# A change to a kernel

A Trainium2 kernel in raw Bass. Each change is traced through the code before it is run; then its result is given, and at the end why.

## The inputs

From the reference program:

~~~python
D_MODEL = 1024
BATCH = 1
SEQ = 1024
DEPTH = 2
DEC_BATCH = 1
DEC_SEQ = 64
PAST_LEN = 256
CHUNK = 64
N_MIXERS = 2
N_LRU_LAYERS = (DEPTH + 1) // 2
N_RWKV_LAYERS = DEPTH // 2
LRU_WIDTH = D_MODEL
LRU_BLOCKS = 8
LRU_BLOCK_DIM = LRU_WIDTH // LRU_BLOCKS
LRU_CONV = 4
LRU_C = 8.0
RWKV_HEAD = 64
RWKV_HEADS = D_MODEL // RWKV_HEAD
DECAY_LORA = 64
AAA_LORA = 64
GATE_LORA = 128
D_FF = 3 * D_MODEL
FFN_CONV = 3
RMS_EPS = 1e-6
GN_EPS = 64e-5
kernel_name = 'hybrid_rglru_rwkv7_convffn_stream_step'
~~~

The reference program's inputs, by name, type and shape:

~~~text
x_prompt: float32 [1, 1024, 1024]
x_sample: float32 [1, 64, 1024]
state_lru_conv: float32 [1, 1, 3, 1024]
state_lru_h: float32 [1, 1, 1024]
state_rwkv_shift: float32 [1, 1, 1024]
state_rwkv_wkv: float32 [1, 1, 16, 64, 64]
state_ffn_conv: float32 [2, 1, 2, 6144]
norm_mix: float32 [2, 1024]
norm_ffn: float32 [2, 1024]
norm_final: float32 [1024]
lru_w_x: float32 [1, 1024, 1024]
lru_b_x: float32 [1, 1024]
lru_w_y: float32 [1, 1024, 1024]
lru_b_y: float32 [1, 1024]
lru_conv_w: float32 [1, 4, 1024]
lru_conv_b: float32 [1, 1024]
lru_ga_w: float32 [1, 8, 128, 128]
lru_ga_b: float32 [1, 8, 128]
lru_gx_w: float32 [1, 8, 128, 128]
lru_gx_b: float32 [1, 8, 128]
lru_lambda: float32 [1, 1024]
lru_w_out: float32 [1, 1024, 1024]
lru_b_out: float32 [1, 1024]
rw_mu: float32 [1, 6, 1024]
rw_w_r: float32 [1, 1024, 1024]
rw_w_k: float32 [1, 1024, 1024]
rw_w_v: float32 [1, 1024, 1024]
rw_w_o: float32 [1, 1024, 1024]
rw_w0: float32 [1, 1024]
rw_w1: float32 [1, 1024, 64]
rw_w2: float32 [1, 64, 1024]
rw_a0: float32 [1, 1024]
rw_a1: float32 [1, 1024, 64]
rw_a2: float32 [1, 64, 1024]
rw_g1: float32 [1, 1024, 128]
rw_g2: float32 [1, 128, 1024]
rw_k_k: float32 [1, 1024]
rw_k_a: float32 [1, 1024]
rw_r_k: float32 [1, 16, 64]
rw_ln_w: float32 [1, 1024]
rw_ln_b: float32 [1, 1024]
ffn_w_up: float32 [2, 1024, 6144]
ffn_conv_w: float32 [2, 3, 6144]
ffn_conv_b: float32 [2, 6144]
ffn_w_down: float32 [2, 3072, 1024]
~~~

## The kernel

This version passes the check below. Parts that the changes do not touch are left out, as marked.

~~~python
from contextlib import ExitStack
import numpy as np
import concourse.bass as bass
from concourse import mybir
ALU = mybir.AluOpType
ACT = mybir.ActivationFunctionType
F32 = mybir.dt.float32
F32R = mybir.dt.float32r
P = 128
D = 1024
KT = D // P
SEQ, DEC = 1024, 64
# ... lines 13 to 20 left out
CHUNK = 64
NCH = (SEQ + DEC) // CHUNK
PACK = NCH * CHUNK
SUMW = PACK // 4
HEADS = 2
# ... lines 26 to 28 left out
BATCHES = [(0, 6), (6, 12), (12, 17)]
NB = len(BATCHES)
JOBS = KT * NB
BW = 6 * CHUNK
LEVELS = 6
MB_ALL = 4 * (LEVELS - 2) + 2
# ... lines 35 to 50 left out
C_IST = C_LV + LEVELS * CHUNK
C_SCAN = C_IST + CHUNK
C_END = C_SCAN + BW
# ... lines 54 to 58 left out
    def at(self, name, n):
        unit = 16 if name.startswith("dma_") else 1
        n += name in PRIMED
        assert n > 0, name
        per = self.per.get(name, 0) if self.turn is not None else 0
        return self.sems[name], self.turn * (unit * per) + unit * n if per else unit * n
    def next(self, name, k=1):
        self.n[name] = self.n.get(name, 0) + k
        return self.at(name, self.n[name])
# ... lines 68 to 98 left out
H_FINAL = 6 * KT
ALONE = 3 * KT
def lows(name, rows):
    both = (rows - ALONE) // 2
# ... lines 103 to 108 stand in the diff
def groups(b, size):
    a, z = BATCHES[b]
    return [(c, min(c + size, z)) for c in range(a, z, size)]
def build(nc, io):
    ctx = ExitStack()
    with ctx:
        base = -(-nc.sbuf_base // 64) * 64
        def at(name, shape, offset, dt=F32):
            return nc.alloc_sbuf_tensor_at(name, [P] + shape, dt, offset=base + offset)
# ... lines 118 to 148 left out
        PRIME = at("PRIME", [len(PRIMED), 2], o); o += 64
        assert o + base <= nc.sbuf_usable_end, (o + base, nc.sbuf_usable_end)
        o = h_at
        AR = at("AR", [NCH, 2, CHUNK], o); o += NCH * 512
# ... lines 153 to 159 stand in the diff
        M = at("M", [6, CHUNK], o); o += BW * 4
        B = at("B", [6, CHUNK], o); o += BW * 4
        NN = at("NN", [2, 6, CHUNK], o); o += 2 * BW * 4
# ... lines 163 to 169 stand in the diff
        Z2 = at("Z2", [NCH, CHUNK + 1], o); o += NCH * (CHUNK + 1) * 4
        assert o <= t_at
        o = t_at
        LW = at("LW", [PACK], o); o += PACK * 4
# ... lines 174 to 178 left out
        X2 = at("X2", [PACK], o); o += PACK * 4
# ... lines 180 to 183 left out
        LV = at("LV", [LEVELS, CHUNK], o); o += LEVELS * CHUNK * 4
        IST = at("IST", [CHUNK], o); o += CHUNK * 4
        SCAN = at("SCAN", [BW], o); o += BW * 4
# ... lines 187 to 191 left out
        PS = ctx.enter_context(nc.psum_tensor("PS", [P, 8, 512], F32))
        ACC = [PS[:, 0:3, 0:CW], PS[:, 3:6, 0:CW]]
        PAIR = PS[:, 3:5, :].rearrange("p b c -> p (b c)")
        names = """dma_w0 dma_w1 dma_const dma_x0 dma_x1 dma_x2 dma_x3 dma_x4 dma_x5 dma_x6 dma_x7 dma_gw0 dma_gw1 dma_fp0 dma_fp1 dma_fs0 dma_fs1
            dma_spill0 dma_spill1 dma_spill2 dma_lr0 dma_lr1 dma_lr2 dma_lr3 dma_lr4 dma_in0 dma_in1 dma_in2 dma_pq0 dma_pq1 dma_pq2 dma_pair dma_sin dma_const2 dma_state
            dma_m0 dma_m1 dma_m2 dma_load0 dma_load1 dma_load2 dma_load3
            dma_y0 dma_y1 dma_st
# ... lines 199 to 205 stand in the diff
        sems = {n: ctx.enter_context(nc.semaphore(n)) for n in names}
        def vec(name, k):
            c = VAT[name] + k
            return V[:, c:c + 1]
        ONES, MG = CO[:, 0:P], CO[:, C_MG:C_MG + P]
        HALF = [slice(0, CHUNK), slice(CHUNK, P)]
# ... lines 212 to 223 left out
        def chunks(t):
            return t.rearrange("p (n c) -> p n c", c=CHUNK)
# ... lines 226 to 232 left out
        def _(sp):
# ... lines 234 to 302 left out
            for tile, a, b in ((LV[:, :, :].rearrange("p l c -> p (l c)"), C_LV, C_IST),
                               (IST[:, :], C_IST, C_SCAN), (SCAN[:, :], C_SCAN, C_END)):
# ... lines 305 to 309 left out
                if z > SEQ:
                    sp.dma_start(tile[:, SEQ:z], src[:, SAMPLE:COLS]).then_inc(*t.made(event))
            def interval(job):
# ... lines 313 to 319 stand in the diff
                if 0 <= job < JOBS:
                    f, b = divmod(job, NB)
                    if job:
# ... lines 323 to 326 left out
                if job >= 1:
# ... lines 328 to 331 left out
                    if b == NB - 1:
                        sp.wait_ge(*t.next("k_s", NCH))
# ... lines 334 to 368 left out
        def _(act):
            t = Tally(act, sems)
            def run(out, in_, func, event, bias=0.0, scale=1.0, n=None, own=True):
                if own and t.latest:
                    act.wait_ge(*t.own())
                act.activation(out, in_, func, bias=bias, scale=scale).then_inc(*t.made(event, n))
            def w_hi(n, ready):
# ... lines 376 to 380 left out
                run(WH[n % 2][:, :, :], RAW[n % 2][:, :, :], ACT.Copy, "w_hi")
# ... lines 382 to 384 left out
            def norm(m, source, n=None, weights=None):
# ... lines 386 to 395 left out
                if weights == "both":
                    w_hi(n, 0)
                if weights in ("both", "two"):
# ... lines 399 to 401 left out
            def h_hi(k, source="h_full", row=None):
                if source:
                    act.wait_ge(*t.next(source))
                run(HH[:, k, :], T[:, 4 + k % 4 if row is None else row, 0:COLS], ACT.Copy, "h_hi")
# ... lines 406 to 410 left out
            norm(0, lambda k: act.wait_ge(*t.at(f"dma_x{k}", 1)), 0, "both")
# ... lines 412 to 426 left out
            def p_hi(slot, src):
                act.wait_ge(*t.next("p_full"))
                run(PH[:, slot, :], src, ACT.Copy, "p_hi")
# ... lines 430 to 506 left out
            def mix_half():
                nonlocal halves
                if halves < len(MIXES) * KT:
# ... lines 510 to 520 left out
                    run(T[:, mix_row(halves), 0:COLS], HF[:, k, PAD:ROW], ACT.Copy, "mixhalf", scale=DV[:, j, k:k + 1])
# ... lines 522 to 532 left out
            for k in range(KT):
                act.wait_ge(*t.at("hf", 2 * k + 3))
                run(HS[:, k, :], HF[:, k, PAD - 2:ROW], ACT.Copy, "h_hi")
# ... lines 536 to 542 left out
            half_acc = lambda h: ACC[m % 2][HALF[h]]
            run(row3(lora)[HALF[0]], half_acc(0), ACT.Tanh, "lora")
            run(row3(lora)[HALF[1]], half_acc(1), ACT.Copy, f"taken{m % 2}", n=m // 2 + 1)
            mix_hi(m + 1, KT - 1)
            evacuate(m + 1, row3(lora_g), ACT.Sigmoid)
            run(TR[:, 0, 0:COLS], lora, ACT.Copy, "lora_hi")
# ... lines 549 to 551 left out
            run(TR[:, 2, 0:COLS], lora_g, ACT.Copy, "lora_hi")
# ... lines 553 to 566 left out
            spill(m, 3, 0, ACT.Copy)
# ... lines 568 to 590 left out
            for f in range(KT):
                spill(m, 2, f, ACT.Copy)
# ... lines 593 to 597 left out
            for j in range(3, 6):
                for f in range(j == 3, KT):
# ... lines 600 to 602 left out
                    spill(m, j, f, ACT.Copy)
# ... lines 604 to 613 left out
            def interval(job):
                has_s, has_l, has_n = 0 <= job < JOBS, 0 <= job + 1 < JOBS, job >= 1
                has_p, has_k = 0 <= job + 2 < JOBS, job + 3 < JOBS
                a, z = BATCHES[job % NB]
                la, lz = BATCHES[(job + 1) % NB]
                pb = (job + 2) % NB
                pa, pz = BATCHES[pb]
                lo, hi = pa * CHUNK, pz * CHUNK
# ... lines 622 to 626 left out
                q, inv = job + 2, job + 1
                def bank(n, chunks_, half=slice(0, P)):
                    return PS[half, n, 0:chunks_ * CHUNK].rearrange("p (n c) -> p n c", c=CHUNK)
                def pair(n, s, half=slice(0, P)):
                    return PAIR[half, 0:n * P].rearrange("p (n s c) -> p n s c", s=2, c=CHUNK)[:, :, s, :]
                def turned(k):
                    if has_l:
                        act.wait_ge(*t.at("k_mb", MB_ALL * inv + (4 * k if k < LEVELS - 1 else MB_ALL)))
                        run(MT[:, la:lz, :], bank(5, lz - la), ACT.Copy, "k_mtc", own=False)
                def scaled_key():
                    if has_k:
                        act.wait_ge(*t.next(f"dma_in{kb}", 10 if kb == NB - 1 else 5))
                        run(X1[:, klo:khi], KK[:, klo:khi], ACT.Copy, "k_kk", scale=PP[:, kf, 0:1], own=False)
                def key_square():
# ... lines 641 to 651 stand in the diff
                        run(X2[:, klo:khi], X2[:, klo:khi], ACT.Ln, "k_ln", scale=float(2 ** LNS), own=False)
                def norm_exp():
                    if has_k:
                        act.wait_ge(*t.at("k_ln", job + 4))
                        run(X2[:, klo:khi], X2[:, klo:khi], ACT.Exp, "k_rn", scale=-0.5, bias=0.5 * LNS * float(np.log(2.0)), own=False)
                def solved_values():
                    if has_s:
                        act.wait_ge(*t.at("k_w", 2 * job + 2))
                        for h in range(HEADS):
                            run(UV[HALF[h], a:z, h, :], pair(z - a, 1, HALF[h]), ACT.Copy, "k_sae", own=False)
                def solved_keys():
                    if has_s:
                        act.wait_ge(*t.at("k_w", 2 * job + 2))
                        run(W[:, 0:z - a, :], pair(z - a, 0), ACT.Copy, "k_we", own=False)
                def decay_in():
                    if has_p:
                        act.wait_ge(*t.next("k_scan"))
                        run(Z2[:, pa:pz, 1:], chunks(Z1[:, lo:hi]), ACT.Exp, "k_ez2", scale=-DECAY, own=False)
                def growth():
                    if has_p:
                        act.wait_ge(*t.at("k_ez2", job + 3))
                        run(Z1[:, lo:hi], Z1[:, lo:hi], ACT.Exp, "k_ez1", scale=DECAY, own=False)
                def key_factor():
                    if has_p:
                        run(X3[:, lo:hi], AA[:, lo:hi], ACT.Identity, "k_ka", scale=PP[:, pf, 1:2], bias=PP[:, pf, 3:4], own=False)
# ... lines 677 to 685 left out
                def values():
                    if has_p:
                        act.wait_ge(*t.next("k_tv", 2))
                        for h in range(HEADS):
                            run(UV[HALF[1 - h], pa:pz, h, :], bank(3, pz - pa, HALF[1 - h]), ACT.Copy, "k_vt", own=False)
                def group_ln():
                    if has_n:
                        act.wait_ge(*t.next("s_var", 2))
                        run(q1, PS[:, 2, 0:(nz - na) * CHUNK], ACT.Ln, "k_gln", scale=1.0 / CHUNK, bias=GN_EPS, own=False)
                def group_exp():
                    if has_n:
                        act.wait_ge(*t.at("k_gln", job))
# ... lines 698 to 712 stand in the diff
                key_square()
                decay_in()
                centred_square()
# ... lines 716 to 721 left out
                group_exp()
                norm_exp()
                turned(3)
                affine()
# ... lines 726 to 731 stand in the diff
            w_hi(W_OUT, M_OUT)
            for k in range(KT):
                if k == 4:
                    act.wait_ge(*t.at("k_out", JOBS))
# ... lines 736 to 747 left out
        def _(pool):
            t = Tally(pool, sems)
            def rest(out, full, hi, wait, event):
# ... lines 751 to 753 left out
                pool.tensor_tensor(out, full, hi, ALU.subtract).then_inc(*t.made(event))
# ... lines 755 to 807 left out
            for q, parts in ((0, ((1, 0, CHUNK), (4, CHUNK, P))), (1, ((5, 0, P),))):
                pool.wait_ge(*t.at(f"dma_w{q}", W_PROJ // 2 + 1))
                for j, a, z in parts:
                    mu = V[:, VAT[f"mu{j}"]:VAT[f"mu{j}"] + KT].unsqueeze(2).to_broadcast([P, KT, z - a])
                    if t.latest:
                        pool.wait_ge(*t.own())
                    pool.tensor_tensor(by_mu(T[:, q, 0:D])[:, :, a:z], RAW[q][:, :, a:z], mu, ALU.mult).then_inc(*t.made("mu_part"))
# ... lines 815 to 836 left out
            def tt(out, x, y, op, event, own=True):
                if own and t.latest:
                    pool.wait_ge(*t.own())
                pool.tensor_tensor(out, x, y, op).then_inc(*t.made(event))
            def interval(job):
                has_l, has_p, has_n = 0 <= job + 1 < JOBS, 0 <= job + 2 < JOBS, job >= 1
                la, lz = BATCHES[(job + 1) % NB]
                pa, pz = BATCHES[(job + 2) % NB]
# ... lines 845 to 854 stand in the diff
                        pool.wait_ge(*t.next("k_ez2"))
                        tt(AR[:, pa:pz, 1, :], chunks(RR[:, lo:hi]), Z2[:, pa:pz, 1:], ALU.mult, "k_arr", own=False)
                def unit_key():
                    if has_p:
                        pool.wait_ge(*t.next("k_rn"))
                        tt(X1[:, lo:hi], X1[:, lo:hi], X2[:, lo:hi], ALU.mult, "k_kn", own=False)
                def taken_key():
                    if has_p:
                        pool.wait_ge(*t.at("k_kn", job + 3))
                        tt(X2[:, lo:hi], X1[:, lo:hi], AA[:, lo:hi], ALU.mult, "k_b", own=False)
                def grown_taken():
# ... lines 866 to 872 stand in the diff
                        pool.wait_ge(*t.next("k_k2"))
                        tt(BK[:, pa:pz, 1, :], chunks(KK[:, lo:hi]), chunks(Z1[:, lo:hi]), ALU.mult, "k_bk1", own=False)
                def normed():
                    if has_n:
                        pool.wait_ge(*t.next("k_grs"))
                        tt(flat(Y)[:, nlo:nhi], flat(Y)[:, nlo:nhi], Q1[:, nlo:nhi], ALU.mult, "k_pn", own=False)
                def with_bonus():
                    if has_n:
                        pool.wait_ge(*t.next("k_pt"))
                        tt(flat(Y)[:, nlo:nhi], flat(Y)[:, nlo:nhi], BON[:, nlo:nhi], ALU.add, "k_padd", own=False)
                def gated():
                    if has_n:
                        b = (job - 1) % NB
# ... lines 886 to 892 stand in the diff
                taken_key()
                grown_taken()
# ... lines 895 to 900 stand in the diff
            w_lo()
            for k in range(KT):
                if k == 4:
# ... lines 904 to 908 left out
        def _(pe):
# ... lines 910 to 1037 left out
            for f in range(KT):
                for q in range(2):
                    pe.wait_ge(*t.at(f"taken{(m + q) % 2}", (m + q) // 2))
                for i, (w, r) in enumerate(((WH[s], 0), (WH[s], 1), (WL[s], 0))):
                    for j in range(CH):
                        for q in range(2):
                            mm = pe.matmul(ACC[(m + q) % 2][:, j, :], w[HALF[q], f, :], TR[HALF[q], r, j * CW:(j + 1) * CW],
# ... lines 1045 to 1065 left out
            def interval(job):
                has_s, has_l, has_n = 0 <= job < JOBS, 0 <= job + 1 < JOBS, job >= 1
                has_p, has_k = 0 <= job + 2 < JOBS, job + 3 < JOBS
                f, b = divmod(job, NB)
                a, z = BATCHES[b]
                la, lz = BATCHES[(job + 1) % NB]
                pb = (job + 2) % NB
                pa, pz = BATCHES[pb]
# ... lines 1074 to 1076 left out
                inv = job + 1
                lm, mc = LEVELS - 2, LEVELS - 2
                def held(*counts):
                    for name, count in counts:
                        if count:
                            pe.wait_ge(*t.at(name, count))
                def mul(out, lhsT, rhs, event=None, first=True):
                    mm = pe.matmul(out, lhsT, rhs, start=first, stop=True, skip_group_check=True)
                    if event:
                        mm.then_inc(*t.made(event))
                def tile(bank, h, i, w=CHUNK):
                    return PS[HALF[h], bank, i * w:(i + 1) * w]
                def sums(src, event, reader, count):
# ... lines 1090 to 1093 left out
                    for h in range(HEADS):
                        mul(PS[HALF[h], 2, 0:src.shape[-1]], CO[HALF[h], C_BD + h * CHUNK:C_BD + (h + 1) * CHUNK],
                            src[HALF[h]], event)
                def key_squares():
                    if has_k:
                        held(("k_sq", job + 4))
                        sums(X2[:, ka * CHUNK:kz * CHUNK], "s_kk", "k_max", job + 4)
                def means():
                    if has_n:
                        held(("k_ys", job))
                        sums(flat(Y)[:, na * CHUNK:nz * CHUNK], "s_mean", "k_cent", job)
                def variances():
                    if has_n:
                        held(("k_csq", job))
                        sums(Q1[:, na * CHUNK:nz * CHUNK], "s_var", "k_gln", job)
                def bonus_sums():
                    if has_p:
# ... lines 1111 to 1134 stand in the diff
                    if has_l:
                        held(("k_mc", mc * inv + k - 1))
                    for i in range(6):
                        if has_s and a + i < z:
                            for h in range(HEADS):
                                mul(PAIR[HALF[h], i * P:(i + 1) * P], W[HALF[h], i, :], G[HALF[h], a + i, h, CHUNK:],
                                    "k_rp" if a + i == z - 1 else None)
                        if has_l and la + i < lz:
                            for h in range(HEADS):
                                mul(tile(6, 1 - h, i), G[HALF[h], la + i, h, 0:CHUNK], M[HALF[h], i, :],
                                    "k_lm" if la + i == lz - 1 else None)
                def fresh_state():
                    if not has_s:
                        return
                    held(("k_sae", 2 * job + 2), ("k_s", NCH * f + a))
                    for i in range(a, z):
                        for h in range(HEADS):
                            mul(tile(0, h, i - a), G[:, i, h, 2 * CHUNK:], UV[:, i, h, :], "k_q" if i == z - 1 else None, i == a)
                def fresh_out():
                    if not has_s:
                        return
                    held(("k_sae", 2 * job + 2), ("k_ys", job))
                    for i in range(a, z):
                        for h in range(HEADS):
                            mul(tile(1, h, i - a), UV[:, i, h, :], G[:, i, h, CHUNK:2 * CHUNK], None, i == a)
                def link(i):
                    c = a + i
                    if not has_s or c >= z or c == 0:
                        return
                    S = SIN if c == NCH - 1 else SS[(c - 1) % 2]
                    held(("k_s", NCH * f + c), *([("dma_sin", f + 1)] if c == NCH - 1 else []),
                         *([("k_pp", job + 1)] if i == 0 else []))
                    for h in range(HEADS):
                        mul(tile(0, h, i), PT[HALF[h], i, :], S[HALF[h], :], "k_ch", False)
                    if i == 0:
                        held(("k_rt", job + 1))
                    for h in range(HEADS):
                        mul(tile(1, h, i), S[HALF[h], :], RT[HALF[h], i, :], "k_y" if c == z - 1 else None, False)
# ... lines 1173 to 1179 stand in the diff
                            mul(tile(6, 1 - h, i - la), NN[p, 1, i - la, :], NN[p, 0, i - la, :], "k_nsq" if i == lz - 1 else None)
                def seed():
                    if not has_l:
                        return
                    held(("k_bx", inv + 1), ("k_nti", inv + 1), ("k_mc", mc * inv), ("k_mtc", (LEVELS - 1) * inv))
                    for i in range(la, lz):
                        end = "k_mb" if i == lz - 1 else None
                        for h in range(HEADS):
                            p = HALF[1 - h]
                            mul(tile(7, h, i - la), NI[p, i - la, :], B[p, i - la, :], end, i == la)
                        for h in range(HEADS):
                            p = HALF[1 - h]
                            mul(tile(5, 1 - h, i - la), B[p, i - la, :], NI[p, i - la, :], end, i == la)
                def left_times(k):
                    if not has_l:
                        return
                    held(("k_mc", mc * inv + k - 1))
                    for i in range(la, lz):
                        for h in range(HEADS):
                            mul(tile(6, 1 - h, i - la), G[HALF[h], i, h, 0:CHUNK], M[HALF[h], i - la, :],
                                "k_lm" if i == lz - 1 else None)
                def grow(k):
                    if not has_l:
                        return
                    held(("k_bm", lm * inv + k - 1), ("k_mtc", (LEVELS - 1) * inv + k - 1))
                    for i in range(la, lz):
                        end = "k_mb" if i == lz - 1 else None
                        if k < LEVELS - 1:
                            for h in range(HEADS):
# ... lines 1209 to 1232 stand in the diff
                                "k_tv" if i == pz - 1 else None)
                def key_turn():
                    if not has_p:
# ... lines 1236 to 1256 stand in the diff
                seed()
                fresh_state()
                moves_and_left(2)
                fresh_out()
# ... lines 1261 to 1270 left out
                bonus_sums()
                left_times(4)
                link(2)
                key_turn()
# ... lines 1275 to 1284 stand in the diff
            for name, n_ in (("k_gln", JOBS), ("k_s", KT * NCH), ("k_ys", JOBS), ("k_rt", JOBS), ("k_pp", JOBS)):
                pe.wait_ge(*t.at(name, n_))
            for f in range(KT):
                up(m, n, fresh=(f == 0))
# ... lines 1289 to 1295 left out
        def _(dve):
            t = Tally(dve, sems)
            def tt(out, a, b, op, event, n=None, own=True):
                if own and t.latest:
                    dve.wait_ge(*t.own())
                dve.tensor_tensor(out, a, b, op).then_inc(*t.made(event, n))
# ... lines 1302 to 1309 left out
            def copy(out, a, event, own=True):
                if own and t.latest:
                    dve.wait_ge(*t.own())
                dve.tensor_copy(out, a).then_inc(*t.made(event))
# ... lines 1314 to 1317 left out
            def add_squares(k):
                dve.wait_ge(*t.next("squared", 2 if k == 1 else 1))
                tt(T[:, 3, 0:COLS], T[:, 3, 0:COLS], T[:, 4 + k % 2, 0:COLS], ALU.add, "summed")
            def h_lo(q, row=None):
                dve.wait_ge(*t.at("h_hi", q + 1))
                k = q % KT
                tt(HL[:, k, :], T[:, 4 + k % 4 if row is None else row, 0:COLS], HH[:, k, :], ALU.subtract, "h_lo1")
            def h_rows(name, at):
                dve.wait_ge(*t.next("rstd"))
                for k in range(KT):
                    stt(T[:, 4 + k % 4, 0:COLS], X[:, k, :], vec(name, k), T[:, 2, 0:COLS], ALU.mult, ALU.mult, "h_full")
# ... lines 1329 to 1331 left out
            def conv(src, out, taps, bias, between=None):
                last = len(taps) - 1
                ts(out, src[:, PAD:ROW], taps[last], bias, ALU.mult, ALU.add, "tap")
                for j in range(last - 1, -1, -1):
# ... lines 1336 to 1338 left out
                    stt(out, src[:, PAD - back:ROW - back], taps[j], out, ALU.mult, ALU.add, "tap" if j else "conv")
            def take(m, d, bias=None):
                dve.wait_ge(*t.at("acc_ready", m + 1))
                x = row3(X[:, d, :])
                if bias is None:
                    tt(x, ACC[m % 2], x, ALU.add, f"taken{m % 2}", m // 2 + 1)
# ... lines 1345 to 1355 left out
            ts(DV[:, 0:6, :].rearrange("p a b -> p (a b)"), V[:, VAT["mu0"]:VAT["mu0"] + 6 * KT], -1.0, 1.0, ALU.mult, ALU.add, "pads")
# ... lines 1357 to 1362 left out
            tt(Z_, Z_, E_, ALU.mult, "pads")
            tt(W_, Z_, Z_, ALU.mult, "pads")
            ts(A_, W_, 1.0 / 15, None, ALU.mult, ALU.bypass, "pads")
            for c in (13, 11, 9, 7, 5, 3):
                stt(A_, A_, 1.0 / c, W_, ALU.add, ALU.mult, "pads")
            stt(A_, A_, 1.0, Z_, ALU.add, ALU.mult, "pads")
            stt(DV[:, 8, :], A_, 2.0, DV[:, 7, :], ALU.mult, ALU.add, "pads")
            ts(DV[:, 8, :], DV[:, 8, :], 4.0, None, ALU.mult, ALU.bypass, "pads")
            ts(DV[:, 12, :], DV[:, 8, :], -2.0, None, ALU.mult, ALU.bypass, "vprep")
# ... lines 1372 to 1377 left out
            def lru_conv(m, f):
                dve.wait_ge(*t.at(f"taken{m % 2}", m // 2 + 1))
                for j in range(3):
                    copy(UB[:, PAD + HIST - 2 + j:PAD + HIST - 1 + j], vec(f"lc{j}", f), "hist")
                copy(ST[:, f, 0:6].rearrange("p (s c) -> p s c", s=2), tails(UB[:, PAD:], 3), "kept")
                conv(UB, U[f % 2], [vec(f"cw{j}", f) for j in range(4)], vec("cb", f))
            def drive(m, f):
                dve.wait_ge(*t.at(f"taken{(m + 1) % 2}", (m + 1) // 2 + 1))
                tt(I, I, U[f % 2], ALU.mult, "post")
            def scale(f):
                dve.wait_ge(*t.next("root"))
                stt(S, R, 1.0, S, ALU.add, ALU.mult, "post")
                tt(S, S, I, ALU.mult, "post")
            def run_on(f):
                fill(R[:, HIST:SAMPLE], 0.0, "post")
                copy(S[:, HIST:SAMPLE], vec("h0", f), "post")
                if t.latest:
                    dve.wait_ge(*t.own())
                dve.tensor_tensor_scan(Q, R, S, 0.0, ALU.mult, ALU.add).then_inc(*t.made("post"))
            def gated(f):
                copy(ST[:, f, 6:8].rearrange("p (s c) -> p s c", s=2), tails(Q, 1), "kept")
                tt(S, Q, T[:, 2 + f % 2, 0:COLS], ALU.mult, "p_full")
# ... lines 1400 to 1425 left out
            def ffn(m, stored):
                def step(s, m):
# ... lines 1428 to 1431 left out
                    for j in range(2):
                        gate, val = T[:, 2 + 2 * j, 0:COLS], T[:, 3 + 2 * j, 0:COLS]
                        dve.wait_ge(*t.at("p_lo", t.n.get("p_full", 0) - 1))
                        for q, out in ((0, gate), (1, val)):
# ... lines 1436 to 1438 left out
                            copy(ub[:, PAD + HIST - 1:PAD + SAMPLE], v[:, 4:6], "hist")
                            copy(FS[b][:, 2 * j + q, :, :], tails(ub[:, PAD:], 2), "kept")
# ... lines 1441 to 1446 left out
                        tt(gate, gate, val, ALU.mult, "p_full")
# ... lines 1448 to 1466 left out
            def rest_of(k):
                dve.wait_ge(*t.at("h_hi", 2 * KT + k + 1))
                tt(HSL[:, k, :], HF[:, k, PAD - 2:ROW], HS[:, k, :], ALU.subtract, "h_lo1")
            dve.wait_ge(*t.next("rstd"))
            fill(HF[:, :, PAD - 2:PAD], 0.0, "hf")
            for k in range(KT):
                stt(HF[:, k, PAD:ROW], X[:, k, :], vec("mix1", k), T[:, 2, 0:COLS], ALU.mult, ALU.mult, "hf")
                copy(HF[:, k, PAD + HIST:PAD + SAMPLE], vec("shift", k), "hf")
# ... lines 1475 to 1478 left out
            copy(ST[:, :, 8:10], HF[:, :, PAD + SEQ - w:ROW].rearrange("p k (s c) -> p k s c", s=2)[:, :, :, w - 1], "hf")
            for i, (j, k) in enumerate((j, k) for j in MIXES for k in range(KT)):
                dve.wait_ge(*t.next("mixhalf"))
                tmp = T[:, mix_row(i), 0:COLS]
                stt(tmp, HF[:, k, PAD - 1:ROW - 1], vec(f"mu{j}", k), tmp, ALU.mult, ALU.add, "h_full")
# ... lines 1484 to 1499 left out
                        dve.wait_ge(*t.own())
                        dve.tensor_copy(row3(lora_row(q)), ACC[mq % 2]).then_inc(*t.made(f"taken{mq % 2}", mq // 2 + 1))
            dve.wait_ge(*t.at("dma_pair", 2 * KT))
# ... lines 1503 to 1508 stand in the diff
                f, b = divmod(job, NB)
                a, z = BATCHES[b]
                la, lz = BATCHES[(job + 1) % NB]
                pb = (job + 2) % NB
                pa, pz = BATCHES[pb]
                lo, hi = pa * CHUNK, pz * CHUNK
# ... lines 1515 to 1519 left out
                q, inv = job + 2, job + 1
                def bank(n, count):
                    return PS[:, n, 0:count * CHUNK].rearrange("p (n c) -> p n c", c=CHUNK)
                def pair(n, s):
                    return PAIR[:, 0:n * P].rearrange("p (n s c) -> p n s c", s=2, c=CHUNK)[:, :, s, :]
                def wide(x, count):
                    return x.unsqueeze(1).to_broadcast([P, count, CHUNK])
                def mask(k):
                    if has_l:
                        dve.wait_ge(*t.next("k_lm", 2))
                        tt(B[:, 0:lz - la, :], bank(6, lz - la), wide(LV[:, k, :], lz - la), ALU.mult, "k_bm", own=False)
                def grown(k):
                    if has_l:
                        dve.wait_ge(*t.at("k_mb", MB_ALL * inv + 4 * k))
                        copy(M[:, 0:lz - la, :], bank(7, lz - la), "k_mc", own=False)
# ... lines 1535 to 1542 stand in the diff
                        tt(B[:, 0:lz - la, :], bank(6, lz - la), wide(IST[:, :], lz - la), ALU.add, "k_bx", own=False)
                def floor():
                    if has_k:
                        dve.wait_ge(*t.next("s_kk", 2))
                        ts(X2[:, klo:khi], PS[:, 2, 0:khi - klo], 1e-24, None, ALU.max, ALU.bypass, "k_max", own=False)
                def scan():
                    if has_p:
                        dve.wait_ge(*t.next(f"dma_in{pb}", 10 if pb == NB - 1 else 5))
                        dve.tensor_tensor_scan(Z1[:, lo:hi], SCAN[:, 0:hi - lo], LW[:, lo:hi], 0.0,
                                               ALU.mult, ALU.add).then_inc(*t.made("k_scan"))
                def key():
                    if has_p:
                        dve.wait_ge(*t.next("k_ka"))
                        tt(KK[:, lo:hi], X3[:, lo:hi], KK[:, lo:hi], ALU.mult, "k_k2", own=False)
                def removal():
                    if has_p:
# ... lines 1559 to 1564 stand in the diff
                        stt(X3[:, lo:hi], RR[:, lo:hi], PP[:, pf, 2:3], KK[:, lo:hi], ALU.mult, ALU.mult, "k_prep", own=False)
                def bonus():
                    if has_p:
                        dve.wait_ge(*t.next("s_bon", 2))
                        if has_n:
                            dve.wait_ge(*t.next("k_padd"))
                        tt(BON[:, lo:hi], PS[:, 2, 0:hi - lo], VV[:, lo:hi], ALU.mult, "k_bonus", own=False)
# ... lines 1572 to 1578 stand in the diff
                           MG.unsqueeze(1).unsqueeze(1).to_broadcast([P, HEADS, n, P]), ALU.mult, "k_gm", own=False)
                def transfer():
                    if has_s:
                        dve.wait_ge(*t.at("k_rp", 2 * job + 2))
                        tt(PT[:, 0:z - a, :], pair(z - a, 1), wide(IST[:, :], z - a), ALU.add, "k_pp", own=False)
                def reading():
                    if has_s:
                        dve.wait_ge(*t.at("k_rp", 2 * job + 2))
                        tt(RT[:, 0:z - a, :], pair(z - a, 0), AR[:, a:z, 1, :], ALU.add, "k_rt", own=False)
                def state(i):
                    c = a + i
                    if not has_s or c >= z:
# ... lines 1591 to 1595 left out
                    if c == NCH - 2 and f:
                        dve.wait_ge(*t.at("dma_state", 2 * f))
                    out = SE[c - NCH + 2] if c >= NCH - 2 else SS[c % 2]
                    ts(out[:, :], PS[:, 0, i * CHUNK:(i + 1) * CHUNK], Z2[:, c, CHUNK:CHUNK + 1], None, ALU.mult, ALU.bypass, "k_s", own=False)
                def centred():
                    if has_n:
                        dve.wait_ge(*t.next("s_mean", 2))
                        stt(flat(Y)[:, ncols], PS[:, 2, 0:(nz - na) * CHUNK], -1.0 / CHUNK, flat(Y)[:, ncols],
                            ALU.mult, ALU.add, "k_cent", own=False)
# ... lines 1605 to 1608 left out
                centred()
                weighted()
                grown(1)
                removal()
# ... lines 1613 to 1618 stand in the diff
                mask(3)
                masked(0)
                grown(3)
                state(1)
# ... lines 1623 to 1633 left out
            dve.wait_ge(*t.at("k_bk1", JOBS))
# ... lines 1635 to 1649 left out
            for k in range(KT):
                stt(HF[:, k, PAD:ROW], X[:, k, :], vec("final", k), T[:, 2, 0:COLS], ALU.mult, ALU.mult, "h_full")
# ... lines 1652 to 1661 left out
def constants():
# ... lines 1663 to 1667 left out
    upto, before = s[:, None] <= s[None, :], s[:, None] < s[None, :]
# ... lines 1669 to 1673 left out
    for level in range(2, LEVELS):
# ... lines 1675 to 1678 left out
    c[:, C_SCAN:] = np.arange(BW)[None, :] % CHUNK != 0
    return c
def layout(a):
# ... lines 1682 to 1724 left out
    pair = np.stack([np.stack([w.reshape(KT, P) for w in ws], -1) for ws in (
        (f("rw_k_k")[0], f("rw_k_a")[0], f("rw_r_k")[0].reshape(-1), zero), (f("rw_ln_w")[0], f("rw_ln_b")[0], zero, zero))])
    wkv = f("state_rwkv_wkv")[0, 0].transpose(0, 2, 1).reshape(KT, P, CHUNK)
    return dict(weights=weights, vectors=vectors, consts=constants(), xT=xT.reshape(KT, P, COLS), gates=gates,
                ffn_vec=v, pair_vec=pair, wkv=wkv)
def outputs(r):
# ... lines 1731 to 1733 left out
    wkv = r["wkv_out"].reshape(2, 1, 1, KT * HEADS, CHUNK, CHUNK).transpose(0, 1, 2, 3, 5, 4)
# ... lines 1735 to 1749 left out
~~~

## The check

Each version is built for the chip and then run in the instruction-level simulator with its race detector on. The run must end, and the outputs must be finite and agree with the reference within bounds. A version can fail by a data race, a semaphore race, a deadlock, NaN or inf, wrong values, a read of memory that it has not written, or a refusal by the build. The simulator fills memory that was never written with NaN and refuses most reads of bytes that still belong to an earlier tile.

## Change 1, to the kernel above

~~~diff
--- before.py
+++ after.py
@@ -103,6 +103,7 @@
     return both + ALONE if name == "h_lo1" else both
 W_FFN1 = N_LRU
 SPILLS = [11, 10, 11]
+SLOTS = 4
 W_PROJ = W_FFN1 + N_FFN
 W_OUT = W_PROJ + N_PROJ
 W_FFN2 = W_OUT + N_OUT
@@ -153,7 +154,7 @@
         G = at("G", [NCH, HEADS, 3 * CHUNK], o); o += NCH * 1536
         MT = at("MT", [NCH, CHUNK], o); o += PACK * 4
         UV = at("UV", [NCH, HEADS, CHUNK], o); o += NCH * 512
-        RA = at("RA", [6, 2, CHUNK], o); o += 2 * BW * 4
+        RA = at("RA", [NCH, 2, CHUNK], o); o += NCH * 512
         W = at("W", [6, CHUNK], o); o += BW * 4
         RT = at("RT", [6, CHUNK], o); o += BW * 4
         PT = at("PT", [6, CHUNK], o); o += BW * 4
@@ -163,7 +164,7 @@
         NI = at("NI", [6, CHUNK], o); o += BW * 4
         assert o <= p_at
         o = p_at
-        BK = at("BK", [NCH, 2, CHUNK], o); o += NCH * 512
+        BK = at("BK", [NCH, SLOTS, CHUNK], o); o += NCH * SLOTS * CHUNK * 4
         Y = at("Y", [NCH, CHUNK], o); o += PACK * 4
         BON = at("BON", [PACK], o); o += PACK * 4
         Z1 = at("Z1", [PACK], o); o += PACK * 4
@@ -199,7 +200,7 @@
             w_hi w_lo acc_ready taken0 taken1 pads vprep absv hist kept tap conv gelu squared primed summed rstd
             h_full h_hi h_lo h_lo1 h_used mixhalf hf p_full p_hi p_lo tan root post
             lora lora_hi lora_lo lr_sig mu_w sh_hi sh_lo mu_part m_clear
-            k_kk k_sq s_kk k_max k_ln k_rn k_scan k_ones k_ez2 k_ez1 k_arr k_ar k_ka k_k2 k_prep k_kn k_bk1 k_b k_bk
+            k_kk k_sq s_kk k_max k_ln k_rn k_scan k_ones k_ez2 k_ez1 k_arr k_ar k_ka k_k2 k_prep k_kn k_bk1 k_b k_bk k_bkh k_eye k_n1 k_ra0
             s_bon k_bonus k_tv k_vt k_g k_gm k_tb k_bkt k_l0 k_nm k_nti k_nsq k_bx k_lm k_bm k_mb k_mc k_mtc k_om
             k_ra k_rae k_w k_we k_sae k_rp k_rt k_pp k_q k_ch k_s k_y k_ys
             s_mean k_cent k_csq s_var k_gln k_grs k_pn k_pt k_padd k_out""".split()
@@ -313,7 +314,7 @@
                 if job + 4 < JOBS:
                     f, b = divmod(job + 4, NB)
                     if job >= -1:
-                        sp.wait_ge(*t.at("k_g", 8 * (job + 2)))
+                        sp.wait_ge(*t.at("k_g", 4 * (job + 2)))
                         sp.wait_ge(*t.at("k_bonus", job + 2))
                     for tile, j in ((LW, 0), (KK, 4), (AA, 1), (RR, 3), (VV, 5)):
                         load(b, f, tile, j, f"dma_in{b}")
@@ -641,11 +642,14 @@
                     if has_k:
                         act.wait_ge(*t.at("k_kk", job + 4))
                         run(X2[:, klo:khi], X1[:, klo:khi], ACT.Square, "k_sq", own=False)
+                def turned_removal():
+                    if has_l:
+                        act.wait_ge(*t.next("k_l0", 2))
+                        run(RA[:, la:lz, 0, :], pair(lz - la, 1), ACT.Copy, "k_ra0", own=False)
                 def spread_out():
-                    if has_s:
-                        act.wait_ge(*t.next("k_ra", 4))
-                        run(RA[:, 0:z - a, :, :].rearrange("p n s c -> p s n c"),
-                            PS[:, 3:5, 0:(z - a) * CHUNK].rearrange("p s (n c) -> p s n c", c=CHUNK), ACT.Copy, "k_rae", own=False)
+                    if has_l:
+                        act.wait_ge(*t.next("k_ra", 2))
+                        run(RA[:, la:lz, 1, :], bank(7, lz - la), ACT.Copy, "k_rae", own=False)
                 def norm_ln():
                     if has_k:
                         act.wait_ge(*t.next("k_max"))
@@ -698,15 +702,15 @@
                         run(q1, q1, ACT.Exp, "k_grs", scale=-0.5, own=False)
                 def keys():
                     if has_p:
-                        act.wait_ge(*t.next("k_tb", 4))
+                        act.wait_ge(*t.next("k_tb", 2))
                         run(G[:, pa:pz, :, 2 * CHUNK:].rearrange("p n h c -> p h n c"),
                             PS[:, 3:5, 0:(pz - pa) * CHUNK].rearrange("p h (n c) -> p h n c", c=CHUNK), ACT.Copy, "k_bkt", own=False)
                 def outputs_y():
                     if has_s:
                         act.wait_ge(*t.next("k_y", 2))
                         run(Y[:, a:z, :], bank(1, z - a), ACT.Copy, "k_ys", own=False)
+                turned_removal()
                 key_factor()
-                spread_out()
                 scaled_key()
                 solved_keys()
                 solved_values()
@@ -726,6 +730,7 @@
                 keys()
                 turned(4)
                 outputs_y()
+                spread_out()
                 turned(5)
             for job in range(-3, JOBS + 1):
                 interval(job)
@@ -845,10 +850,23 @@
                 lo, hi = pa * CHUNK, pz * CHUNK
                 na, nz = BATCHES[(job - 1) % NB]
                 nlo, nhi = na * CHUNK, nz * CHUNK
+                def near_left():
+                    if has_p:
+                        n = pz - pa
+                        pool.wait_ge(*t.at("k_gm", 2 * job + 6))
+                        if has_l:
+                            pool.wait_ge(*t.at("k_nsq", 2 * job + 4))
+                            pool.wait_ge(*t.at("k_nti", job + 2))
+                        for h in range(HEADS):
+                            tt(NN[HALF[1 - h], 1, 0:n, :], G[HALF[h], pa:pz, h, 0:CHUNK],
+                               LV[HALF[h], 1, :].unsqueeze(1).to_broadcast([CHUNK, n, CHUNK]), ALU.mult, "k_n1", own=False)
                 def unit_plus():
-                    if has_l:
-                        pool.wait_ge(*t.next("k_nm"))
-                        tt(NI[:, 0:lz - la, :], NN[:, 1, 0:lz - la, :], IST[:, :].unsqueeze(1).to_broadcast([P, lz - la, CHUNK]),
+                    if has_p:
+                        n = pz - pa
+                        pool.wait_ge(*t.at("k_n1", 2 * job + 6))
+                        if has_l:
+                            pool.wait_ge(*t.at("k_mb", MB_ALL * (job + 1) + 4))
+                        tt(NI[:, 0:n, :], NN[:, 1, 0:n, :], IST[:, :].unsqueeze(1).to_broadcast([P, n, CHUNK]),
                            ALU.add, "k_nti", own=False)
                 def receptance():
                     if has_p:
@@ -866,7 +884,7 @@
                     if has_p:
                         pool.wait_ge(*t.at("k_ez1", job + 3))
                         pool.wait_ge(*t.at("k_b", job + 3))
-                        tt(BK[:, pa:pz, 0, :], chunks(X2[:, lo:hi]), chunks(Z1[:, lo:hi]), ALU.mult, "k_bk", own=False)
+                        tt(BK[HALF[0], pa:pz, 0, :], chunks(X2[HALF[0], lo:hi]), chunks(Z1[HALF[0], lo:hi]), ALU.mult, "k_bk", own=False)
                 def grown_key():
                     if has_p:
                         pool.wait_ge(*t.at("k_ez1", job + 3))
@@ -886,7 +904,6 @@
                         pool.wait_ge(*t.next(f"dma_pq{b}", 2 if b == NB - 1 else 1))
                         pool.wait_ge(*t.at("k_padd", job))
                         tt(GG[:, nlo:nhi], flat(Y)[:, nlo:nhi], GG[:, nlo:nhi], ALU.mult, "k_out", own=False)
-                unit_plus()
                 unit_key()
                 receptance()
                 grown_key()
@@ -895,6 +912,8 @@
                 normed()
                 with_bonus()
                 gated()
+                near_left()
+                unit_plus()
             for job in range(-3, JOBS + 1):
                 interval(job)
             t.latest = None
@@ -1111,24 +1130,21 @@
                         held(("k_prep", q + 1))
                         sums(X3[:, pa * CHUNK:pz * CHUNK], "s_bon", "k_bonus", q + 1)
                 def spread():
-                    if not has_s:
+                    if not has_l:
                         return
-                    if has_l:
-                        held(("k_nm", inv + 1))
-                    for i in range(a, z):
-                        end = "k_ra" if i == z - 1 else None
+                    held(("k_mc", mc * (inv + 1)), ("k_vt", 2 * inv + 2))
+                    for i in range(la, lz):
                         for h in range(HEADS):
-                            mul(tile(3, 1 - h, i - a), AR[HALF[h], i, 0, :], IST[HALF[h], :], end)
-                        for h in range(HEADS):
-                            mul(tile(4, 1 - h, i - a), G[HALF[1 - h], i, h, 0:CHUNK], UV[HALF[1 - h], i, h, :], end)
+                            mul(tile(7, 1 - h, i - la), G[HALF[1 - h], i, h, 0:CHUNK], UV[HALF[1 - h], i, h, :],
+                                "k_ra" if i == lz - 1 else None)
                 def solved():
                     if not has_s:
                         return
-                    held(("k_mtc", (LEVELS - 1) * (job + 1)), ("k_rae", job + 1))
+                    held(("k_mtc", (LEVELS - 1) * (job + 1)), ("k_rae", job + 1), *([("k_ra0", inv + 1)] if has_l else []))
                     for i in range(a, z):
                         for h in range(HEADS):
                             mul(PAIR[HALF[h], (i - a) * P:(i - a + 1) * P], MT[HALF[1 - h], i, :],
-                                RA[HALF[1 - h], i - a, :, :].rearrange("p s c -> p (s c)"), "k_w" if i == z - 1 else None)
+                                RA[HALF[1 - h], i, :, :].rearrange("p s c -> p (s c)"), "k_w" if i == z - 1 else None)
                 def moves_and_left(k):
                     if has_s:
                         held(("k_we", job + 1), ("k_sae", 2 * job + 2))
@@ -1173,7 +1189,7 @@
                 def powers():
                     if not has_l:
                         return
-                    held(("k_nm", inv + 1), ("k_bm", lm * inv))
+                    held(("k_nm", inv + 1), ("k_n1", 2 * inv + 2), ("k_bm", lm * inv))
                     for i in range(la, lz):
                         for h in range(HEADS):
                             p = HALF[1 - h]
@@ -1209,24 +1225,25 @@
                                 mul(tile(7, h, i - la), MT[HALF[1 - h], i, :], B[HALF[1 - h], i - la, :], end, False)
                         for h in range(HEADS):
                             mul(tile(5, 1 - h, i - la), B[HALF[1 - h], i - la, :], MT[HALF[1 - h], i, :], end, False)
+                def both(h, i):
+                    return BK[HALF[h], i, h:h + 2, :].rearrange("p s c -> p (s c)")
                 def products(g):
                     if not has_p:
                         return
                     ga, gz = groups(pb, 4)[g]
                     if g == 0:
-                        held(("k_bk", q + 1), ("k_bk1", q + 1), ("k_arr", q + 1), ("k_ar", q + 1), ("k_vt", 2 * q + 2),
+                        held(("k_bk", q + 1), ("k_bkh", q + 1), ("k_bk1", q + 1), ("k_arr", q + 1), ("k_ar", q + 1), ("k_vt", 2 * q + 2),
                              *([("k_pp", job + 1)] if has_s else []))
                     else:
                         held(("k_gm", 2 * q + 1))
                     for i in range(ga, gz):
-                        for s in range(2):
-                            for h in range(HEADS):
-                                mul(tile(3 + h, (h + s) % 2, i - ga, P), BK[HALF[h], i, s, :],
-                                    AR[HALF[h], i, :, :].rearrange("p s c -> p (s c)"), "k_g" if i == gz - 1 else None)
+                        for h in range(HEADS):
+                            mul(PS[:, 3 + h, (i - ga) * P:(i - ga + 1) * P], both(h, i),
+                                AR[HALF[h], i, :, :].rearrange("p s c -> p (s c)"), "k_g" if i == gz - 1 else None)
                 def value_turn():
                     if not has_p:
                         return
-                    held(*([("k_rt", job + 1), ("k_pp", job + 1)] if has_s else [("k_nm", inv + 1)]))
+                    held(*([("k_rt", job + 1), ("k_pp", job + 1)] if has_s else [("k_nm", inv + 1), ("k_ra0", inv + 1)] if has_l else []))
                     for i in range(pa, pz):
                         for h in range(HEADS):
                             mul(tile(3, 1 - h, i - pa), VV[HALF[h], i * CHUNK:(i + 1) * CHUNK], IST[HALF[h], :],
@@ -1236,21 +1253,17 @@
                         return
                     held(("k_gm", 2 * q + 2))
                     for i in range(pa, pz):
-                        for s in range(2):
-                            for h in range(HEADS):
-                                mul(tile(3 + h, (h + s) % 2, i - pa), BK[HALF[h], i, s, :], IST[HALF[h], :],
-                                    "k_tb" if i == pz - 1 else None)
-                def lower(s):
+                        for h in range(HEADS):
+                            mul(PS[:, 3 + h, (i - pa) * CHUNK:(i - pa + 1) * CHUNK], both(h, i), IST[HALF[h], :],
+                                "k_tb" if i == pz - 1 else None)
+                def lower():
                     if not has_p:
                         return
-                    held(("k_bkt", q + 1))
+                    held(("k_bkt", q + 1), ("k_eye", 1))
                     for i in range(pa, pz):
-                        x, y = BK[:, i, 0, :], AR[:, i, 0, :]
-                        if s == 0:
-                            x, y = y, x
                         for h in range(HEADS):
-                            mul(tile(3 + s, 1 - h, i - pa), x[HALF[h]], y[HALF[h]], "k_l0" if s and i == pz - 1 else None)
-                spread()
+                            mul(PAIR[HALF[1 - h], (i - pa) * P:(i - pa + 1) * P], AR[HALF[h], i, 0, :],
+                                BK[HALF[h], i, 2 * h::3 - 2 * h, :], "k_l0" if i == pz - 1 else None)
                 powers()
                 means()
                 solved()
@@ -1275,10 +1288,10 @@
                 link(3)
                 grow(4)
                 link(4)
-                lower(0)
+                lower()
                 left_times(5)
                 link(5)
-                lower(1)
+                spread()
                 grow(5)
             for job in range(-3, JOBS + 1):
                 interval(job)
@@ -1503,6 +1516,7 @@
             ts(PP[:, :, 3], PP[:, :, 1], -1.0, 1.0, ALU.mult, ALU.add, "k_om")
             fill(Z2[:, :, 0:1], 1.0, "k_ones")
             dve.wait_ge(*t.at("dma_const2", 3))
+            copy(BK[:, :, 3, :], IST[:, :].unsqueeze(1).to_broadcast([P, NCH, CHUNK]), "k_eye")
             def interval(job):
                 has_s, has_l, has_n = 0 <= job < JOBS, 0 <= job + 1 < JOBS, job >= 1
                 has_p, has_k = 0 <= job + 2 < JOBS, job + 3 < JOBS
@@ -1535,8 +1549,7 @@
                 def near():
                     if has_l:
                         dve.wait_ge(*t.next("k_l0", 2))
-                        tt(NN[:, :, 0:lz - la, :], PS[:, 3:5, 0:(lz - la) * CHUNK].rearrange("p s (n c) -> p s n c", c=CHUNK),
-                           LV[:, 0:2, :].unsqueeze(2).to_broadcast([P, 2, lz - la, CHUNK]), ALU.mult, "k_nm", own=False)
+                        tt(NN[:, 0, 0:lz - la, :], pair(lz - la, 0), wide(LV[:, 0, :], lz - la), ALU.mult, "k_nm", own=False)
                 def one_more():
                     if has_l:
                         dve.wait_ge(*t.next("k_nsq", 2))
@@ -1559,6 +1572,11 @@
                         dve.wait_ge(*t.next("k_kn"))
                         dve.wait_ge(*t.next("k_ez2"))
                         stt(AR[:, pa:pz, 0, :], chunks(X1[:, lo:hi]), -1.0, Z2[:, pa:pz, 0:CHUNK], ALU.mult, ALU.mult, "k_ar", own=False)
+                def grown_half():
+                    if has_p:
+                        dve.wait_ge(*t.next("k_b"))
+                        dve.wait_ge(*t.at("k_ez1", job + 3))
+                        tt(BK[HALF[1], pa:pz, 2, :], chunks(X2[HALF[1], lo:hi]), chunks(Z1[HALF[1], lo:hi]), ALU.mult, "k_bkh", own=False)
                 def weighted():
                     if has_p:
                         dve.wait_ge(*t.at("k_k2", job + 3))
@@ -1572,7 +1590,7 @@
                 def masked(g):
                     if has_p:
                         ga, gz = groups(pb, 4)[g]
-                        dve.wait_ge(*t.next("k_g", 4))
+                        dve.wait_ge(*t.next("k_g", 2))
                         n = gz - ga
                         tt(G[:, ga:gz, :, 0:P].rearrange("p n h c -> p h n c"),
                            PS[:, 3:5, 0:n * P].rearrange("p h (n c) -> p h n c", c=P),
@@ -1613,6 +1631,7 @@
                 reading()
                 mask(2)
                 transfer()
+                grown_half()
                 grown(2)
                 state(0)
                 floor()
~~~

### Trace

1. Hunks in order.
 - `SLOTS = 4`; `RA` becomes [NCH,2,CHUNK]; `BK` gets four slots.
 - New semaphores `k_bkh k_eye k_n1 k_ra0`.
 - SP waits for `k_g` at 4 per job instead of 8.
 - ACT: new `turned_removal` (banks 3-4 into RA slot 0); `spread_out` reads bank 7, moved late; `keys` waits 2.
 - Pool: new `near_left` (G into NN slot 1); `unit_plus` moved to the end; `grown_taken` limited to half 0.
 - PE: `spread` goes to bank 7, late; `solved`, `powers`, `products`, `value_turn`, `key_turn` and `lower` are rewritten.
 - DVE: `k_eye` copy; `near` writes slot 0 only; new `grown_half`; `masked` waits 2.

2. Space. The h region holds AR 8704, G 26112, MT 4352, UV 8704, RA 8704, W/RT/PT 4608, M/B 3072, NN 3072 and NI 1536, or 68864 bytes. The p region holds BK 17408, Y, BON and Z1 13056, Z2 4420, or 34884. `h_at`, `p_at` and `t_at` are set in left-out lines, so neither total can be compared with its limit.

3. Are the four slots assigned correctly? `both(0,i)` takes slots 0:2 on partitions 0-63: b from Pool `k_bk`, key from `k_bk1`. `both(1,i)` takes slots 1:3 on 64-127: key, then b from `k_bkh`. One 128-column matmul therefore puts b at rows 0-63 for h=0 and at 64-127 for h=1, which is where `(h + s) % 2` put it. `lower` uses 0::3 (slots 0,3) and 2::1 (slots 2,3), hence b and the identity. The identity is written once by `k_eye` after `dma_const2`, and `held(("k_eye", 1))` covers it. That rhs has a three-dimensional pattern against a 128-column output; 2 x 64 equals 128, so sizes agree.

4. Counts. `products` marks its last chunk once per head: 2 per group, 4 per job. `masked` takes 2 and SP waits 4*(job+2). `key_turn` gives 2 and `keys` takes 2. `lower` gives 2; ACT and DVE each take 2. `spread` gives 2 and ACT takes 2. At job -1, inv=0: `solved` is skipped and `spread_out` makes `k_rae`=1; job 0 waits for 1. These agree.

5. Does `near_left` read and overwrite safely? Job -2 (q=0) waits `k_gm` 2, the two groups of batch 0. Job -1 waits `k_gm` 4, `k_nsq` 2 and `k_nti` 1: `powers` of inversion 0 is complete and the one previous `unit_plus` is too. At job 21, the last with `has_p`, `k_gm` is 48 = 2*24 and `k_nsq` 46 = 2*23. G rows HALF[h], columns 0:64, are b times AR0; the output half 1-h is what `powers` reads. Both inputs start in the same half and are SBUF, which Pool may access. LV is visible because `k_gm` follows DVE's `dma_const2` wait. The Trainium skill does not state whether a Pool output may start on other partitions than its inputs, so no fault is claimed. The later same-engine reader waits on `k_n1`.

6. Can `unit_plus` overwrite NI while `seed` reads it? At job -1 it waits for `k_mb` 0+4, exactly the four increments of seed 0. The next `seed` requires `k_nti` inv+1, and `powers` requires `k_n1` 2*inv+2; both were produced one job earlier. Closed.

7. Bank 7. `spread` holds `k_mc` 4*(inv+1), so all four `grown` copies are finished; `grow(5)` writes only bank 5. The next `seed` follows `solved` on PE, which waits `k_rae`; it also waits `k_mtc`, whose final `turned(5)` follows `spread_out` on ACT. No accumulation survives to be cleared. RA now spans all chunks, so writes at la:lz do not meet `solved` reading a:z.

8. `grown_half` waits `k_b` and `k_ez1`. X2 is next rewritten by `key_square` two jobs later, after `norm_ln` has waited for `k_max`, issued by DVE after `grown_half`. Could this wait form a cycle? Printed DVE order puts `floor` after it, so `growth` must precede `norm_ln` on ACT; those calls lie in left-out lines 716-721. No cycle is shown.

9. Banks 3-4 after `lower`. Each 128-column output holds the product in columns 0:64 and the transpose in 64:128, so six chunks occupy bank 3 (four) and bank 4 (two), all 128 partitions. `near` runs on DVE: `dve.wait_ge(*t.next("k_l0", 2))`, then reads `pair(lz - la, 0)`. `turned_removal` runs on ACT: `act.wait_ge(*t.next("k_l0", 2))`, then reads `pair(lz - la, 1)`. Columns differ, banks and quadrants do not. Is one ordered after the other?

10. Neither names the other's event: `near` makes `k_nm` and `turned_removal` makes `k_ra0`; only PE waits for these, in `powers`, `solved` and `value_turn`. In job -1, ACT begins with `turned_removal` after job -2, in which `has_l` is false, so no `turned(5)` or `spread_out` holds ACT back. Both engines can be released by the same second increment of `lower`. In later jobs ACT first passes `turned(5)`, which usually delays it, but no printed wait orders it after `near`. The place of `near()` in DVE's call list is left out; its data feed `powers`, first on PE, which points to an early call.

11. Before the change DVE alone read the `lower` result, and ACT read banks 3-4 only after `spread`, which held `k_nm`. That order has gone. The Trainium skill's PSUM page says two engines on one bank and quadrant collide even when both read, and even at disjoint columns. Whether the checker treats a read-read pair as its bank conflict is the uncertain point.

12. PE writers do respect both readers: `solved` holds `k_ra0` and follows `powers` with `k_nm`; job -1 `value_turn` holds both. So no overwrite race arises there.

13. Weighing: slots, counts and inversion buffers close. The only fault the printed lines support is the unordered ACT and DVE access to banks 3-4, reached first in job -1. The forecast is a bank-conflict race, with a substantial chance of passing if read pairs are not checked.

Verdict before the run: it fails with a data race (chance of passing: 48 in 100).

### Result

The version failed with a data race.

~~~text
PsumBankConflict: PSUM bank conflict (core 0): Activation READ(PS) and the earlier DVE READ(PS) both use PSUM bank 3, partitions 0-31, and nothing orders them: the earlier instruction is DVE instruction #672 and engine Activation is only synchronized with DVE instructions through #670.
Prior Instruction I-30573 : DVE TensorTensor wait:S[k_l0]>=2 out=[dt.float32@NN_89_set:[[768, 128], [1, 384]]] in=[dt.float32@PS_set+1536:[[4096, 128], [128, 6], [1, 64]], dt.float32@LV_105_set:[[384, 128], [0, 6], [1, 64]]] op=AluOpType.mult  update:S[k_nm]++1
Current Instruction I-2416 : ACT Activation wait:S[k_l0]>=2 out=[dt.float32@RA_83_set:[[2176, 128], [128, 6], [1, 64]]] in=[dt.float32@PS_set+1600:[[4096, 128], [128, 6], [1, 64]], 0, 1, 0] func=ActivationFunctionType.Copy  update:S[k_ra0]++1
~~~

## Trying a fix

Steps 9 to 11 found it: ACT I-2416 (`k_ra0`) and DVE #672 (`k_nm`) both wait for `k_l0` at 2 and read PS bank 3, partitions 0-31, while ACT is synchronized with DVE only through #670. The repair makes `turned_removal` wait for `near`'s own `k_nm`.

~~~diff
--- before.py
+++ after.py
@@ -646,4 +646,5 @@
                     if has_l:
                         act.wait_ge(*t.next("k_l0", 2))
+                        act.wait_ge(*t.at("k_nm", job + 2))
                         run(RA[:, la:lz, 0, :], pair(lz - la, 1), ACT.Copy, "k_ra0", own=False)
                 def spread_out():
~~~

`near` makes one `k_nm` per job with `has_l`, starting at job -1, so `job + 2` names the current one and separates the two reads of banks 3-4. A cycle would need `near` to depend on ACT work behind `turned_removal`; the message excludes that for job -1, since such a dependence would have ordered the pair. Later jobs rest on the left-out DVE call order, though PE's `powers` needs `k_nm` early. A second, hidden fault is the main risk. Chance of passing: 77 in 100.

The patched version failed with a data race.

~~~text
RaceCondition: Serialization hazard (Pool instruction with Q7 core 4 writing SBUF partitions 64-79 then Pool instruction with Q7 core 0 writing SBUF partitions 64-79): the earlier instruction is Pool instruction #214 and engine Pool is only synchronized with Pool instructions through #213 when the current instruction issues; two Q7 cores both reading, or both writing, the same 16 SBUF partitions at the same time can corrupt data and hang the Pool engine (seen on trn2 hardware). Make the Pool engine wait for the earlier instruction's completion before it issues the current one.
Earlier instruction:
I-4466 :  PL TensorTensor wait:S[k_padd]>=1 out=[dt.float32@GG_98_set:[[1088, 128], [1, 384]]] in=[dt.float32@Y_92_set:[[1088, 128], [1, 384]], dt.float32@GG_98_set:[[1088, 128], [1, 384]]] op=AluOpType.mult  update:S[k_out]++1
Current instruction:
[cut]
~~~

### A second try, on top of the first

The bank 3 conflict no longer shows; a second fault that it hid does. Pool #214 is `gated` of job 1: it covers 128 partitions, so core 4 writes `GG` partitions 64-79. The current instruction is cut. It is likely the first `tt` of `near_left`: its operands are 64 partitions wide, with cores counted from each operand's start, so core 0 writes `NN[HALF[1]]` at 64-79. `near_left` waits for `k_gm`, `k_nsq` and `k_nti`. `k_gm` covers the products' Pool inputs, and `gated` itself waited for `k_padd`, but nothing covers its own `k_out`. Change 1 placed `near_left()` behind `gated()`. The repair must wait for `k_out` at `job` before the first half. The two halves use cores 0-3 alike, and `unit_plus` already waits for both through `k_n1`.

~~~diff
--- before.py
+++ after.py
@@ -856,4 +856,6 @@
                         n = pz - pa
                         pool.wait_ge(*t.at("k_gm", 2 * job + 6))
+                        if has_n:
+                            pool.wait_ge(*t.at("k_out", job))
                         if has_l:
                             pool.wait_ge(*t.at("k_nsq", 2 * job + 4))
~~~

`gated` makes one `k_out` per job from job 1, so the count equals `job`, and Pool waits only for its own earlier instruction; no cycle can form. Without `has_n`, `k_gm` already covers `grown_taken` and the Pool products before it. `unit_plus` separates the crossed halves from the next job's full-width `unit_key`. What remains is a third fault behind this one, in later jobs or in the space totals, though the build has already accepted the layout. Chance of passing: 80 in 100.

The patched version passed the check.

The pass shows that the patched version closes both reported faults; it was not run on a chip. The current instruction of the second message is cut; that it is the first half of `near_left` is inferred from core 0 writing partitions 64-79, and the pass with the added wait agrees. Both waits cure real hazards. They give up the overlap of `turned_removal` with `near` and of the first half of `near_left` with `gated`. Waiting for `k_ra0` in `near` would be another place to order the reads, subject to the left-out DVE call order. The kept `k_l0` wait in `turned_removal` adds nothing, since `near` already waits for it.

## Why change 1 failed

Two rules decide. By the first message and the Trainium skill's PSUM page, two engines on one bank and quadrant collide, reads against reads and disjoint columns included. Before the change, ACT's reads of banks 3-4 came after PE work that held `k_nm`: `value_turn` in job -1, `spread` from job 0.

The second rule is Pool's: two Q7 cores must not both write, or both read, the same 16 partitions at once, and consecutive Pool instructions do not hold the cores back from each other. The printed Pool calls in `interval` were full width before the change, so each core kept to its own 16 partitions. `near_left` brought the crossed halves.

A chip would be harmed whenever the two PSUM reads overlap: the skill page reports the collision error and mostly wrong data for colliding readers. That was not run on this kernel.

The trace in hindsight. The forecast was right about the first failure. Steps 9 and 10 decided it: they found both readers released by one `lower` increment in job -1.

Step 11 is false for that trip: "ACT read banks 3-4 only after `spread`, which held `k_nm`". In job -1 the old `spread` returned at `if not has_s`; the protection there was `value_turn`, holding `("k_nm", inv + 1)`. From job 0 the statement holds in every job in which `near` runs.

Step 13's "The only fault the printed lines support" is false as well. Step 5 checked the later Pool reader through `k_n1`, but not the full-width `gated` in front of `near_left`, which uses other cores on the same partitions.

The result settles the doubt of steps 11 and 13: the checker does object to a read-read pair. The pass of the patched version settles that step 2's totals fit, that step 8's waits form no cycle, and that the check accepts step 5's shifted Pool output once it is ordered.

To carry over. When a change hands part of a PSUM result to a second engine, check that one read is ordered after the other's completion, directly or through other waits; a shared wait on the producing matmul does not order two reads of one bank and quadrant, even at different columns. When it adds a Pool instruction with an operand that starts at another partition, check whether different Q7 cores touch the same 16 partitions as in an earlier or later Pool instruction. If so, and both read or both write them, the earlier one's completion must be ordered before the later one issues, by a direct wait, through other waits or by an explicit drain, since program order does not order the Q7 cores.
